# A change to a kernel

A Trainium2 kernel in raw Bass. Each change is traced through the code before it is run; then its result is given, and at the end why.

## The inputs

From the reference program:

~~~python
D_MODEL = 1024
BATCH = 1
SEQ = 512
DEPTH = 2
DEC_BATCH = 8
DEC_SEQ = 1
PAST_LEN = 2048
PAGE_SIZE = 128
N_AB_LAYERS = (DEPTH + 1) // 2
N_C_LAYERS = DEPTH // 2
FOX_HEADS = 4
FOX_DIM = 128
FOX_W = FOX_HEADS * FOX_DIM
Q_BLOCK = 128
GDN_HEADS = 4
GDN_DK = 128
GDN_DV = 128
GDN_QK_W = GDN_HEADS * GDN_DK
GDN_V_W = GDN_HEADS * GDN_DV
GDN_CONV_DIM = 2 * GDN_QK_W + GDN_V_W
CONV_W = 4
GDN_CHUNK = 64
AB_SPLITS = (FOX_W, 2 * FOX_W, 3 * FOX_W, 3 * FOX_W + FOX_HEADS,
             3 * FOX_W + FOX_HEADS + GDN_CONV_DIM,
             3 * FOX_W + FOX_HEADS + GDN_CONV_DIM + GDN_V_W,
             3 * FOX_W + FOX_HEADS + GDN_CONV_DIM + GDN_V_W + GDN_HEADS)
AB_IN = 3 * FOX_W + FOX_HEADS + GDN_CONV_DIM + GDN_V_W + 2 * GDN_HEADS
AB_MIX_W = FOX_W + GDN_V_W
RET_HEADS = 8
RET_DK = 128
RET_DV = 256
RET_QK_W = RET_HEADS * RET_DK
RET_V_W = RET_HEADS * RET_DV
RET_CHUNK = 128
C_IN = 2 * RET_QK_W + 2 * RET_V_W
ROPE_BASE = 10000.0
D_FF = 2816
EPS = 1e-6
~~~

The reference program's inputs, by name, type and shape:

~~~text
x_prompt: float32 [1, 512, 1024]
x_sample: float32 [8, 1, 1024]
cache_fox_k: float32 [1, 160, 128, 4, 128]
cache_fox_v: float32 [1, 160, 128, 4, 128]
cache_fox_logf: float32 [1, 160, 128, 4]
page_table: int32 [8, 16]
state_gdn_conv: float32 [1, 8, 3, 1536]
state_gdn_S: float32 [1, 8, 4, 128, 128]
state_ret_S: float32 [1, 8, 8, 128, 256]
norm_g: float32 [2, 3, 1024]
final_norm_g: float32 [1024]
ffn_w_gu: float32 [2, 2, 1024, 5632]
ffn_w_down: float32 [2, 2, 2816, 1024]
ab_w_in: float32 [1, 1024, 3596]
ab_w_out: float32 [1, 1024, 1024]
fox_b_f: float32 [1, 4]
gdn_conv_w: float32 [1, 4, 1536]
gdn_A_log: float32 [1, 4]
gdn_dt_bias: float32 [1, 4]
gdn_norm_g: float32 [1, 128]
c_w_in: float32 [1, 1024, 6144]
c_w_out: float32 [1, 2048, 1024]
ret_norm_g: float32 [1, 2048]
~~~

## The kernel

This version passes the check below. Parts that the changes do not touch are left out, as marked.

~~~python
from contextlib import ExitStack
import numpy as np
import concourse.bass as bass
from concourse import mybir
F32 = mybir.dt.float32
F32R = mybir.dt.float32r
I32 = mybir.dt.int32
ALU = mybir.AluOpType
ACT = mybir.ActivationFunctionType
AX = mybir.AxisListType.X
P = 128
D_MODEL, D_FF = 1024, 2816
# ... lines 13 to 25 left out
LEVELS = 7
NEG = -1e30
CONST_PARTS = [("ident", P), ("maskneg", P), ("incl", P), ("later", P),
               ("levels", LEVELS * P), ("rope", 2 * TOK), ("dmat", RET_HEADS * P), ("qdec", RET_HEADS * P),
               ("kdec", RET_HEADS), ("chunkdec", RET_HEADS), ("stepdec", RET_HEADS)]
CONST_AT = {}
# ... lines 32 to 35 left out
ROW_LOGF, ROW_GC, ROW_BETA, ROW_NEGC = 0, 32, 64, 96
def shape_constants():
# ... lines 38 to 40 left out
    def put(name, a):
        at, n = CONST_AT[name]
        c[:, at:at + n] = a.reshape(P, n)
# ... lines 44 to 47 left out
    lev = np.zeros((P, LEVELS, P), f)
    for n in range(LEVELS):
# ... lines 50 to 68 left out
class Steps:
    def __init__(self, sem, names):
        self.sem, self.names, self.next = sem, names, 0
        self.opened = 0
    def done(self, instruction, name):
        assert self.names[self.next % len(self.names)] == name, (name, self.names[self.next % len(self.names)])
        self.next += 1
        instruction.then_inc(self.sem, 1)
    def value(self, name, turn=0):
        return turn * len(self.names) + (self.names.index(name) + 1) + self.opened
    def turns(self, n):
        return len(self.names) * n + self.opened
def hold(engine, sem, value, least=1):
# ... lines 82 to 86 left out
def await_step(engine, steps, name, turn=0):
    hold(engine, steps.sem, steps.value(name, turn))
def trunk_program(nc, x_prompt, x_sample, cache_k, cache_v, cache_logf, page_table, state_conv, state_gdn, state_ret,
# ... lines 90 to 96 left out
    def at(name, shape, offset, dt=F32):
# ... lines 98 to 100 left out
    def new(name, shape, dt=F32, area="main"):
        offset = cursor[area]
        cursor[area] = offset + -(-4 * int(np.prod(shape[1:])) // 32) * 32
        return at(name, shape, offset, dt)
    with ctx:
        def sem(name):
            return ctx.enter_context(nc.semaphore(name))
# ... lines 108 to 144 left out
        def bank(b, n=512):
            return ACC[b // 2][:, b % 2, 0:n]
# ... lines 147 to 157 left out
        used = sem("used")
# ... lines 159 to 191 left out
        final_copied = Steps(sem("final_copied"), [f"tok{n}" for n in range(NBLK)] + ["sample"])
# ... lines 193 to 196 left out
        LEV = new("LEV", [P, LEVELS, P], area="ab")
        R = new("R", [P, TOK], area="ab")
# ... lines 199 to 210 left out
        cursor["fp"] = cursor["fs"] = cursor["gd"] = cursor["abwork"]
# ... lines 212 to 226 left out
        KPAGES = [at(f"KPAGES{n}", [P, 2, KBATCH, FOX_HEADS * P], a) for n, a in enumerate((mo_at, ring_at))]
        PROD = [at(f"PROD{n}", [P, KBATCH, FOX_HEADS * P], a + PAGES_BYTES) for n, a in enumerate((mo_at, ring_at))]
        CONVROWS = at("CONVROWS", [DEC * (CONV_W - 1), CONV_CH * P], mo_at + PAGES_BYTES * 3 // 2)
        TAILS = new("TAILS", [DEC + CONV_W - 1, CONV_CH * P], area="fp")
        PREV = new("PREV", [P, CONV_CH, DEC, CONV_W - 1], area="fp")
        VPAGES = at("VPAGES", [P, N_PAGES, FOX_HEADS * P], ring_at)
# ... lines 233 to 237 left out
        gate_dve = Steps(sem("gate_dve"), ["z", "az", "t", "g", "logf", "c", "negc"] + [f"gc{n}" for n in range(NBLK)]
                         + ["gcs", "rt", "rts"])
        gate_act = Steps(sem("gate_act"), ["fac", "e", "l", "beta"])
        gate_pe = Steps(sem("gate_pe"), ["rt"])
        fp_pe = Steps(sem("fp_pe"), ["ktok", "vtok", "score0", "score1", "score2", "score3", "turn0", "pv0",
                                     "turn1", "pv1", "turn2", "pv2", "turn3", "pv3"])
        fp_act = Steps(sem("fp_act"), ["q", "k", "v", "sel", "ktok", "exp0", "exp1", "exp2", "exp3", "pt0", "pt1",
                                       "pt2", "pt3", "hi"])
        fp_dve = Steps(sem("fp_dve"), ["vtok"] + [f"{w}{q}" for q in range(NBLK) for w in ("max", "neg")]
# ... lines 247 to 254 left out
        v_pool = Steps(sem("v_pool"), [f"{s}{w}" for s in range(2) for w in ("p2", "own", "add2", "p", "add", "fold")])
        v_pe = Steps(sem("v_pe"), [f"{s}{w}" for s in range(2) for w in ("raw", "folded")])
# ... lines 257 to 263 left out
        fs_pe = Steps(sem("fs_pe"), ["tok", "later", "total", "snew", "turn", "max", "den"])
        fs_act = Steps(sem("fs_act"), ["ktok", "vtok", "exp", "expn", "hi"])
        fs_dve = Steps(sem("fs_dve"), ["suf15"] + [f"suf{g}" for g in range(14, -1, -1)]
                       + ["addlater", "qk", "scale", "addcn", "sn", "mx", "mxc", "dg", "m", "sub", "subn", "dn", "den", "rinv",
                          "norm", "normn", "vn", "add", "lo"])
        AB_UNIT, AB_TILE = unit_at["ab_in"], tile_at["ab_in"]
        AB_FREE = AB_TILE + AB_CH + 1 + 4
        SCALE = float(P) ** -0.5
        GQ, GK, GV = AB_CONV, AB_CONV + 4, AB_CONV + 8
        NJ = GDN_HEADS * DEC
        GCH = [P, GDN_HEADS, P]
        (KTS, VTS, GAM, EG, KBT, QET, AT, ATS, ATTN, XI, XIT, T1, VB, KBE, KDE, WT, VNEW, STATE) = (
            new(n, GCH, area="gd") for n in ("KTS", "VTS", "GAM", "EG", "KBT", "QET", "AT", "ATS", "ATTN", "XI", "XIT",
                                             "T1", "VB", "KBE", "KDE", "WT", "VNEW", "STATE"))
        SS = new("SS", [P, NJ, P], area="gd")
        assert cursor["gd"] <= cursor["abwork"] + 4 * (2 * KD + AB_CONV) * TOK
        cursor["gs"] = cursor["abwork"]
        KQ = new("KQ", [P, NJ, 2], area="gs")
        KC, QKP, EGS, VN2, W1, W2 = (new(n, [P, GDN_HEADS, DEC], area="gs") for n in ("KC", "QKP", "EGS", "VN2", "W1", "W2"))
        BEQ = new("BEQ", [P, 3, NJ], area="gs")
        KTK, VTK = (new(n, [NJ, P], area="gs") for n in ("KTK", "VTK"))
        VBD = new("VBD", [NJ, 2, DEC, P], area="gs")
        ROWSEL_ONE, NORM_ROWS = 35, 64
        SQH = at("SQH", [P, 2 * GDN_HEADS, TOK], cursor["abwork"])
        SQO, NRM = (at(n, [P, GDN_HEADS, TOK], cursor["abwork"] + a) for n, a in (("SQO", 12 * 1024), ("NRM", 12 * 1024 + 4 * GDN_HEADS * TOK)))
        assert cursor["gs"] <= cursor["abwork"] + 12 * 1024
        def row_select(r):
            return ROWSEL[:, ROWSEL_ONE - r:ROWSEL_ONE - r + NORM_ROWS]
        KDC, EGC, BEGE = (new(n, [P, GDN_HEADS], area="ab") for n in ("KDC", "EGC", "BEGE"))
        tails_stored = sem("tails_stored")
        gdn_stored = sem("gdn_stored")
        convrows_in = sem("convrows_in")
        ss_in = sem("ss_in")
        gp_pe = Steps(sem("gp_pe"), ["prev", "tails"])
        gp_act = Steps(sem("gp_act"), ["prev", "tail0", "tail1", "tail2"])
        cv_dve = Steps(sem("cv_dve"), ["z", "p3", "s0", "p2", "s1", "p1", "s2", "w3"])
        cv_act = sem("cv_act")
        ln_act = Steps(sem("ln_act"), ["sqq", "sqk", "stdq", "stdk"])
        ln_pe = Steps(sem("ln_pe"), ["sum"] + [f"b{j}" for j in range(2 * GDN_HEADS)])
        ln_dve = Steps(sem("ln_dve"), ["inv"] + [f"mul{j}" for j in range(2 * GDN_HEADS)])
        gl_pe = Steps(sem("gl_pe"), ["gcb", "bb", "ktok", "vtok", "a", "qk"]
                      + ["t0"] + [f"{w}{n}" for n in range(1, LEVELS) for w in (("t", "x", "xt") if n < LEVELS - 1 else ("t", "xt"))]
# ... lines 306 to 313 stand in the diff
        gs_act = Steps(sem("gs_act"), ["egs", "beq", "kt", "vt"])
        gs_dve = Steps(sem("gs_dve"), ["kq0", "kq1", "kc", "qkp", "a1", "a2", "a3", "o1", "o2", "o3"]
                       + ["bd0", "bd1", "s0", "bd2", "s1", "bd3", "s2", "s3"])
        go_act = Steps(sem("go_act"), ["sq", "std", "hi"])
        go_pe = Steps(sem("go_pe"), ["sum"] + [f"b{j}" for j in range(GDN_HEADS)])
        go_dve = Steps(sem("go_dve"), ["inv"] + [f"norm{j}" for j in range(GDN_HEADS)] + ["gate", "lo"])
        FOX_PROBS = fs_dve.value("vn")
        FOX_END = fs_dve.value("lo")
        RCH = 2 * RET_HEADS
        RMOH = new("RMOH", [P, RCH, TOK], F32R, "ret")
        RGATE = at("RGATE", [P, RCH, TOK], cursor["ret"])
        RMOL = new("RMOL", [P, RCH, TOK], F32R, "ret")
        QB = [new(f"QB{i}", [P, TOK], area="ret") for i in range(2)]
        KB = [new(f"KB{i}", [P, TOK], area="ret") for i in range(2)]
        VBH = [new(f"VBH{i}", [P, 2, TOK], area="ret") for i in range(2)]
        VTK_R = new("VTK_R", [P, NBLK, RET_DV], area="ret")
        cursor["retc"] = max(cursor["retc"], cursor["ret"])
        ROPE = new("ROPE", [P, 2, TOK], area="retc")
        DMAT = new("DMAT", [P, RET_HEADS, P], area="retc")
        QDEC = new("QDEC", [P, RET_HEADS, P], area="retc")
        DECS = new("DECS", [P, 3, RET_HEADS], area="retc")
        KD_ = SQ[:, 0:SEQ].rearrange("p (n d) -> p n d", n=NBLK)
        def ring_tail(name, n, shape):
            assert 4 * int(np.prod(shape[1:])) <= 4 * (KH - KD) * P
            return at(name, shape, ring_at + 4 * (n * KH + KD) * P)
        SALL = [ring_tail(f"SALL{n}", n + 2, [P, RET_DV]) for n in range(NBLK)]
        SSR = new("SSR", [P, DEC, RET_DV], area="retc")
        VSC = new("VSC", [P, 2, DEC], area="retc")
        WSC = new("WSC", [P, 2, DEC], area="retc")
        QSD, QKR = (new(n, [P, DEC], area="retc") for n in ("QSD", "QKR"))
        KVT = ring_tail("KVT", 0, [DEC, 3 * P])
        ATT = TH
        KBLK = TH[0:DEC, 0:DEC // 2 * P].rearrange("j (b d) -> j b d", b=DEC // 2)
        ret_consts_in = sem("ret_consts_in")
        rp_act = Steps(sem("rp_act"), ["q", "k"])
        rp_dve = Steps(sem("rp_dve"), ["qc", "qs", "q", "kc", "ks", "k"])
        rm_pe = Steps(sem("rm_pe"), ["ktok", "v0", "v1", "a", "kv", "o", "cross", "mean", "tok", "var", "r0", "r1", "r2", "r3"])
        rm_act = Steps(sem("rm_act"), ["vt0", "vt1", "o0", "o1", "tk", "sq0", "sq1", "std", "si0", "hi0", "si1", "hi1"])
        rm_dve = Steps(sem("rm_dve"), ["kd", "att", "qd", "qsd", "qkp", "vsc", "s0", "s1", "s2", "s3", "ov", "os", "c0", "c1",
                                       "kb0", "ga0", "inv", "n0", "n1", "u0", "u1", "kb1", "g0", "lo0", "ga1", "u2", "u3", "g1", "lo1"])
        states_stepped = sem("states_stepped")
        rss_in = sem("rss_in")
        rss_stored = sem("rss_stored")
        rsp_stored = sem("rsp_stored")
        RU, RTILE = unit_at["ret_in"], tile_at["ret_in"]
# ... lines 359 to 367 left out
        OPENED = {"act": (gl_act,), "dve": (gl_dve,)}
        for group in OPENED.values():
# ... lines 370 to 380 left out
        def _(sp):
# ... lines 382 to 389 left out
            def load_up(f):
                w = w_gu[f // 2, f % 2].rearrange("(k p) c -> p k c", p=P)
                u0 = unit_at[f"up{f}"]
                with sp.Fori(0, KF // 2) as i:
                    for s in range(4):
                        col = (s % 2) * D_FF + P * (s // 2) + 2 * P * i
                        load_unit(u0 + 4 * i + s, (u0 + s) % 2, KD, w[:, :, bass.ds(col, P)])
            def load_down(f):
                w = w_down[f // 2, f % 2].rearrange("(s k p) c -> p s k c", p=P, k=KH)
                u0 = unit_at[f"down{f}"]
                with sp.Fori(0, KD // 2) as i:
                    for s in range(4):
                        load_unit(u0 + 4 * i + s, (u0 + s) % 2, KH,
                                  w[:, s % 2, :, bass.ds(2 * P * i + P * (s // 2), P)])
# ... lines 404 to 418 left out
            sp.dma_start(LEV[:, :, :], consts[:, c0:c0 + n].rearrange("p (l c) -> p l c", l=LEVELS)).then_inc(lev_in, 16)
            sp.dma_start(PT_SB[:, :], page_table.rearrange("b (o g) -> o (b g)", o=1)).then_inc(pt_in, 16)
            load_up(0)
            load_down(0)
# ... lines 423 to 425 left out
            for f0, turns, shift in ((AB_K, 1, 0), (AB_CONV, 2, FOX_HEADS)):
                with sp.Fori(0, turns) as i:
                    for m in range(8):
                        load_unit(AB_UNIT + f0 + 8 * i + m, (AB_UNIT + m) % 2, KD,
                                  abw[:, :, bass.ds(P * (f0 + m) + shift + 8 * P * i, P)])
                        if f0 == AB_K and m == 0:
                            sp.wait_ge(used, AB_UNIT + 2)
# ... lines 433 to 435 left out
            for at_col, c0, dst_sem in ((ROW_LOGF, 3 * 512, raw_in[slot]), (ROW_GC, 3588, small_in), (ROW_BETA, 3592, small_in)):
# ... lines 437 to 447 left out
            sp.dma_start(conv_sample[0][:, CONV_W - 2, :], TAILS[CONV_W - 1:, :]).then_inc(tails_stored, 16)
            sp.wait_ge(used, AB_UNIT + AB_CH + 3)
            with sp.Fori(0, FOX_HEADS) as h:
                for m in range(2):
                    load_keys(sp, 1, m, N_PAGES * (EARLY + m) + KBATCH * h, 4 * EARLY + 2 * h + m)
                await_step(sp, fp_act, "ktok", h)
                sp.dma_start(fk_prompt[0, 0].rearrange("(n p) h d -> p n h d", p=P)[:, :, bass.ds(h, 1), :]
                             .rearrange("p n a d -> p n (a d)"), KT).then_inc(fk_stored, 16)
                await_step(sp, fp_dve, "vtok", h)
                sp.dma_start(fv_prompt[0, 0].rearrange("(n p) h d -> p n h d", p=P)[:, :, bass.ds(h, 1), :]
                             .rearrange("p n a d -> p n (a d)"), VT).then_inc(fv_stored, 16)
            sp.wait_ge(fk_stored, 16 * FOX_HEADS + 16)
            sp.wait_ge(fv_stored, 16 * FOX_HEADS + 16)
            sp.wait_ge(tails_stored, 64)
            sp.wait_ge(sum_done, DEC * N_PAGES // KBATCH + 1)
            sp.wait_ge(fs_dve.sem, FOX_PROBS)
            for h in range(GDN_HEADS):
                sp.dma_start(SS[:, h * DEC:(h + 1) * DEC, :], state_gdn[0][:, h].rearrange("b k v -> k b v")).then_inc(ss_in, 16)
            with sp.Fori(0, NBLK) as c:
                for s in range(2):
                    last, turn = 1 - s, c if s == 1 else c - 1
                    for m, steps, name in ((2, v_pool, "add2"), (3, v_pe, "raw"), (s, v_pool, "add"), (last, v_pe, "folded")):
                        await_step(sp, steps, f"{last}{name}", turn)
                        for g in range(4 * m, 4 * m + 4):
                            page = sp.value_load(PT_SB[0:1, bass.ds(2 * N_PAGES * c + (N_PAGES * s + g), 1)], min_val=0, max_val=N_POOL - 1)
                            sp.dma_start(VPAGES[:, g, :], cache_v[0, bass.ds(page, 1)].rearrange("a t h d -> (a t) (h d)"))\
                              .then_inc(vpage_in[m], 16)
            abo = ab_out[0].rearrange("(k p) c -> p k c", p=P)
            def load_out(i):
                for s in range(2):
                    load_unit(unit_at["ab_out"] + 2 * i + s, (unit_at["ab_out"] + s) % 2, KD,
                              abo[:, :, bass.ds(2 * P * i + P * s, P)])
            sp.wait_ge(v_pe.sem, v_pe.value("1folded", NBLK - 1))
            load_out(0)
            sp.wait_ge(gl_dve.sem, gl_dve.value("s", NBLK - 1))
            store(gs_prompt[0, 0].rearrange("h k v -> k h v"), STATE[:, :, :])
            for h in range(GDN_HEADS):
                sp.wait_ge(gs_dve.sem, gs_dve.value(f"s{h}"))
                store(gs_sample[0][:, h].rearrange("b k v -> k b v"), SS[:, h * DEC:(h + 1) * DEC, :])
            sp.wait_ge(stored, 16 * stores[0])
            sp.sem_inc(gdn_stored, 1)
            with sp.Fori(1, KD // 2) as i:
# ... lines 490 to 504 stand in the diff
                first = ret_first(h)
                n = 0
                if parity is not None and not (isinstance(h, int) and h == RET_HEADS):
                    for col in (h * P, h * P + RET_HEADS * P, h * RET_DV + V0, h * RET_DV + V0 + P):
                        load_unit(RU + first + n, (RU + n) % 2, KD, cw[:, :, bass.ds(col, P)])
                        n += 1
                if not (isinstance(h, int) and h == 0):
                    for col in ((h - 1) * RET_DV + G0, (h - 1) * RET_DV + G0 + P):
                        load_unit(RU + first + n, (RU + n) % 2, KD, cw[:, :, bass.ds(col, P)])
                        n += 1
            ret_turns(sp, load_turn)
            co = c_out[0].rearrange("(s k p) c -> p s k c", p=P, k=KD)
            with sp.Fori(0, KD // 2) as i:
                for s in range(4):
                    load_unit(unit_at["ret_out"] + 4 * i + s, (unit_at["ret_out"] + s) % 2, KD,
                              co[:, s % 2, :, bass.ds(2 * P * i + P * (s // 2), P)])
            load_up(3)
            sp.wait_ge(rsp_stored, 16 * RET_HEADS + 16)
            sp.wait_ge(rss_stored, 16 * RET_HEADS + 16)
            load_down(3)
            sp.wait_ge(final_copied.sem, final_copied.value("tok3"))
            store(y_prompt[0].rearrange("(n p) d -> p n d", p=P), YTOK[:, :, :])
            sp.wait_ge(final_copied.sem, final_copied.value("sample"))
            store(y_sample.rearrange("b o d -> (b o) d"), YTOKS[:, :])
            sp.wait_ge(stored, 16 * stores[0])
        @block.gpsimd
        def _(pool):
            def split_unit(unit, slot, nk, raw_count):
                hold(pool, raw_in[slot], 16 * raw_count, 16)
                hold(pool, used, unit + 1)
                pool.tensor_tensor(WHI[:, slot, 0:nk, :], RAW[:, slot, 0:nk, :], ZERO[:, :].broadcast_to([P, nk, P]),
                                   ALU.add).then_inc(hi_split, 1)
                hold(pool, hi_split, unit + 1)
                pool.tensor_tensor(WLO[:, slot, 0:nk, :], RAW[:, slot, 0:nk, :], WHI[:, slot, 0:nk, :].bitcast(F32),
                                   ALU.subtract).then_inc(split, 1)
            def split_phase(name, nk, turns, body):
                u0 = unit_at[name]
                with pool.Fori(0, turns) as i:
                    for s in range(body):
                        split_unit(u0 + body * i + s, (u0 + s) % 2, nk, (body // 2) * i + (u0 + s) // 2 + 1)
            pool.sem_inc(split, 2)
            pool.memset(ZERO[:, :], 0.0).then_inc(zero_set, 1)
# ... lines 547 to 577 left out
            def split_turn(h, parity):
                first = ret_first(h)
                units = 4 if isinstance(h, int) and h == 0 else 2 if isinstance(h, int) and h == RET_HEADS else 6
                for n in range(units):
                    half_count = (RU + first + n) // 2 if isinstance(h, int) else 3 * h - 1 + (RU + n) // 2
                    split_unit(RU + first + n, (RU + n) % 2, KD, half_count + 1)
# ... lines 584 to 588 left out
        def _(pe):
            def project(unit, slot, nk, acc, hi, lo, k0=0, last=True, ready=None, late=None):
# ... lines 591 to 603 left out
                ins.then_inc(used, 1)
# ... lines 605 to 631 left out
            pe.sem_inc(used, 2)
# ... lines 633 to 636 left out
            for d in range(KD):
                if d >= 4:
                    pe.wait_ge(tile_free, d + 1)
                elif d == 3:
# ... lines 641 to 698 left out
            with pe.Fori(0, FOX_HEADS) as h:
# ... lines 700 to 712 left out
                def values(q):
                    await_step(pe, fp_act, f"pt{q}", h)
                    for k in range(q + 1):
                        ins = pe.matmul(bank(4)[:, q * P:(q + 1) * P], VT[:, k, :], PTR[:, q % 2, k, :], start=k == 0, stop=k == q)
                    fp_pe.done(ins, f"pv{q}")
# ... lines 718 to 726 left out
                for q in range(NBLK):
                    turn(q)
                    values(q)
# ... lines 730 to 754 left out
                for n in range(2):
                    ins = pe.matmul(ACC[1 + j % 3][:, n, 0:HALF], IDENT[0:NORM_ROWS, r:r + 1].broadcast_to([NORM_ROWS, P]),
                                    TA[0:NORM_ROWS, n * HALF:(n + 1) * HALF], start=True, stop=True)
                ln_pe.done(ins, f"b{j}")
            pe.wait_ge(ln_dve.sem, ln_dve.value(f"mul{2 * GDN_HEADS - 1}"))
            def per_head(b, left, right, start=True, stop=True):
                for h in range(GDN_HEADS):
                    ins = pe.matmul(bank(b)[:, h * P:(h + 1) * P], left(h), right(h), start=start, stop=stop)
                return ins
            with pe.Fori(0, NBLK) as c:
                def rows_of(c=c):
                    return R[:, bass.ds(c * P, P)]
                def values(s, part):
                    if part == "raw":
                        if s == 0:
                            hold(pe, vo_copied, c + 1)
                        hold(pe, vpage_in[3], 64 * (2 * c + s + 1), 64)
                        pages = range(3 * 4, 4 * 4)
                    else:
                        await_step(pe, v_pool, f"{s}fold", c)
                        pages = range(4 * s, 4 * s + 2)
                    for g in pages:
                        for h in range(FOX_HEADS):
                            probs = SC[:, bass.ds(2 * c + s, 1), g, h:h + 1].rearrange("p a c -> p (a c)") if part == "raw" else ONES[:, 0:1]
                            ins = pe.matmul(bank(7)[:, s * FOX_HEADS + h:s * FOX_HEADS + h + 1], VPAGES[:, g, h * P:(h + 1) * P], probs,
                                            start=s == 0 and g == 12 and h == 0, stop=part != "raw" and g == pages[-1],
                                            skip_group_check=True)
                    v_pe.done(ins, f"{s}{part}")
                await_turns(pe, gl_dve, c)
                await_turns(pe, gl_act, c)
                gl_pe.done(per_head(0, lambda h: IDENT[:, ROW_GC + h:ROW_GC + h + 1].broadcast_to([P, P]), lambda h: rows_of()), "gcb")
                gl_pe.done(per_head(1, lambda h: IDENT[:, ROW_BETA + h:ROW_BETA + h + 1].broadcast_to([P, P]), lambda h: rows_of()), "bb")
                values(0, "raw")
                await_step(pe, gl_act, "vts", c)
                for b, tile, name in ((2, KTS, "ktok"), (3, VTS, "vtok")):
                    for h in range(GDN_HEADS):
                        ins = pe.transpose(bank(b)[:, h * P:(h + 1) * P], tile[:, h, :], IDENT[:, :])
                    gl_pe.done(ins, name)
                await_step(pe, gl_dve, "kbt", c)
                gl_pe.done(per_head(4, lambda h: KTS[:, h, :], lambda h: KBT[:, h, :]), "a")
                gl_pe.done(per_head(5, lambda h: KTS[:, h, :], lambda h: PRJ[:, GQ + h, bass.ds(c * P, P)]), "qk")
                for n in range(LEVELS):
# ... lines 797 to 810 stand in the diff
                gl_pe.done(per_head(2, lambda h: KBE[:, h, :], lambda h: XIT[:, h, :]), "wt")
                await_step(pe, gl_act, "wt", c)
                gl_pe.done(per_head(3, lambda h: WT[:, h, :], lambda h: STATE[:, h, :]), "ws")
                await_step(pe, gl_dve, "vn", c)
                for h in range(GDN_HEADS):
                    pe.matmul(bank(4)[:, h * P:(h + 1) * P], STATE[:, h, :], QET[:, h, :], start=True, stop=False)
                    ins = pe.matmul(bank(4)[:, h * P:(h + 1) * P], VNEW[:, h, :], ATTN[:, h, :], start=False, stop=True)
                gl_pe.done(ins, "o")
                gl_pe.done(per_head(5, lambda h: KDE[:, h, :], lambda h: VNEW[:, h, :]), "s")
                values(1, "folded")
            pe.wait_ge(gl_dve.sem, gl_dve.value("s", NBLK - 1))
            pe.wait_ge(gl_act.sem, gl_act.value("o", NBLK - 1))
            pe.wait_ge(ss_in, 16 * GDN_HEADS)
            pe.wait_ge(gs_dve.sem, gs_dve.value("qkp"))
            for j in range(NJ):
                ins = pe.matmul(bank(0)[:, 2 * j:2 * j + 2], SS[:, j, :], KQ[:, j, :], start=True, stop=True)
            gs_pe.done(ins, "r")
            for k, row in ((0, ROW_BETA), (1, ROW_GC)):
                for h in range(GDN_HEADS):
                    pe.matmul(bank(1)[:, k * NJ + h * DEC:k * NJ + (h + 1) * DEC], IDENT[:, row + h:row + h + 1].broadcast_to([P, P]),
                              R[:, SEQ:TOK], start=True, stop=True)
            gs_pe.done(pe.matmul(bank(1)[:, 2 * NJ:3 * NJ], ONES[:, :], QKP[:, :, :].rearrange("p h b -> p (h b)"), start=True, stop=True), "bc")
            gs_pe.done(pe.transpose(bank(2)[0:NJ, 0:P], KC[:, :, :].rearrange("p h b -> p (h b)"), IDENT[:, :]), "kt")
            pe.wait_ge(gs_dve.sem, gs_dve.value("a3"))
            gs_pe.done(pe.transpose(bank(3)[0:NJ, 0:P], VN2[:, :, :].rearrange("p h b -> p (h b)"), IDENT[:, :]), "vt")
            pe.wait_ge(gs_act.sem, gs_act.value("vt"))
            for h in range(GDN_HEADS):
                pe.wait_ge(gs_dve.sem, gs_dve.value(f"bd{h}"))
                if h >= 2:
                    pe.wait_ge(gs_dve.sem, gs_dve.value(f"s{h - 2}"))
                for n in range(2):
                    ins = pe.matmul(ACC[2 + h % 2][:, n, :], KTK[:, :], VBD[:, h % 2, 4 * n:4 * n + 4, :].rearrange("j b d -> j (b d)"),
                                    start=True, stop=True)
                gs_pe.done(ins, f"up{h}")
            pe.wait_ge(go_act.sem, go_act.value("sq"))
            for j in range(GDN_HEADS):
                for n in range(2):
                    ins = pe.matmul(ACC[0][0:NORM_ROWS, n, 0:HALF], row_select(j), SQO[:, j, n * HALF:(n + 1) * HALF],
                                    start=j == 0, stop=j == GDN_HEADS - 1)
            go_pe.done(ins, "sum")
            pe.wait_ge(gs_dve.sem, gs_dve.value(f"s{GDN_HEADS - 1}"))
            pe.wait_ge(go_dve.sem, go_dve.value("inv"))
            for j in range(GDN_HEADS):
                if j >= 2:
                    pe.wait_ge(go_dve.sem, go_dve.value(f"norm{j - 2}"))
                for n in range(2):
                    ins = pe.matmul(ACC[2 + j % 2][:, n, 0:HALF], IDENT[0:NORM_ROWS, j:j + 1].broadcast_to([NORM_ROWS, P]),
                                    TA[0:NORM_ROWS, n * HALF:(n + 1) * HALF], start=True, stop=True)
                go_pe.done(ins, f"b{j}")
            pe.wait_ge(fs_dve.sem, FOX_END)
            with pe.Fori(0, KD // 2) as i:
                for s in range(2):
                    hold(pe, tile_free, tile_at["ab_out"] + 2 * i + s + 3)
                    project(unit_at["ab_out"] + 2 * i + s, (unit_at["ab_out"] + s) % 2, KD, s, MOH, MOL,
                            late=(FOX_HEADS, go_dve.sem, go_dve.value("lo")))
            up(1)
# ... lines 867 to 873 stand in the diff
                count = [0]
                def tile():
                    n = count[0]
                    count[0] += 1
                    hold(pe, tile_free, RTILE + first + n + 3)
                    project(RU + first + n, (RU + n) % 2, KD, n % 2, XH, XL, ready=(xl_ready, KD * 4 + 1))
                def turned(b, source, name):
                    for n in range(NBLK):
                        ins = pe.transpose(bank(b)[:, n * P:(n + 1) * P], source(n), IDENT[:, :])
                    rm_pe.done(ins, name)
                def update(n):
                    if n >= 2:
                        await_step(pe, rm_dve, f"u{n - 2}", g)
                    for b in range(2):
                        ins = pe.matmul(bank(6 + n % 2)[:, b * RET_DV:(b + 1) * RET_DV], KBLK[:, (2 * n + b) % (DEC // 2), :],
                                        KVT[:, P:3 * P], start=True, stop=True)
                    rm_pe.done(ins, f"r{n}")
                if not is_last:
                    tile()
                if is_first:
                    statistics(4)
                if not is_first:
                    hold(pe, tile_free, RTILE + first + 4)
                    await_step(pe, rp_dve, "k", g)
                    hold(pe, states_stepped, g + 1)
                    turned(4, lambda n: KB[o][:, n * P:(n + 1) * P], "ktok")
                    turned(5, lambda n: VBH[o][:, 0, n * P:(n + 1) * P], "v0")
                    turned(6, lambda n: VBH[o][:, 1, n * P:(n + 1) * P], "v1")
                    for n in range(NBLK):
                        ins = pe.matmul(bank(7)[:, n * P:(n + 1) * P], KB[o][:, n * P:(n + 1) * P], QB[o][:, n * P:(n + 1) * P],
                                        start=True, stop=True)
                    rm_pe.done(ins, "a")
                if not is_last:
                    tile()
                if not is_first:
                    await_step(pe, rm_dve, "att", g)
                    await_step(pe, rm_act, "vt1", g)
                    for n in range(NBLK):
                        ins = pe.matmul(bank(6 + n // 2)[:, (n % 2) * RET_DV:(n % 2 + 1) * RET_DV], KD_[:, n, :], VTK_R[:, n, :],
                                        start=True, stop=True)
                    rm_pe.done(ins, "kv")
                if not is_last:
# ... lines 916 to 976 left out
        def _(act):
# ... lines 978 to 1031 left out
            act.wait_ge(used, AB_UNIT + 2)
# ... lines 1033 to 1051 left out
            gate_act.done(act.activation(R[ROW_BETA:ROW_BETA + 4, :], TH[ROW_BETA:ROW_BETA + 4, :], ACT.Exp), "beta")
# ... lines 1053 to 1108 left out
            with act.Fori(0, NBLK) as c:
                def chunk_of(first):
                    return PRJ[:, first:first + GDN_HEADS, bass.ds(c * P, P)]
                await_turns(act, gl_dve, c)
                gl_act.done(act.activation(KTS[:, :, :], chunk_of(GK), ACT.Copy), "kts")
                gl_act.done(act.activation(VTS[:, :, :], chunk_of(GV), ACT.Copy), "vts")
                await_step(act, gl_dve, "gd", c)
                gl_act.done(act.activation(GAM[:, :, :], GAM[:, :, :], ACT.Exp), "gam")
                gl_act.done(act.activation(EG[:, :, :].rearrange("p h i -> p (h i)"), bank(0), ACT.Exp), "eg")
                gl_act.done(act.activation(KDC[:, :], KDC[:, :], ACT.Exp), "kdc")
                gl_act.done(act.activation(EGC[:, :], RT[:, bass.ds(c, 1), ROW_GC:ROW_GC + 4].rearrange("p a h -> p (a h)"), ACT.Exp), "egc")
                for n in range(1, LEVELS):
# ... lines 1121 to 1128 left out
                await_step(act, v_pe, "1folded", c)
# ... lines 1130 to 1155 left out
            act.wait_ge(ret_consts_in, 64)
# ... lines 1157 to 1211 left out
        def _(dve):
# ... lines 1213 to 1227 left out
            def update(name, scale, per_chunk=2):
                u0, r = unit_at[name], UPDATE[name]
                clear_squares(r)
                with dve.Fori(0, KD // 2) as i:
                    for s in range(2):
                        d = 2 * i + s
                        hold(dve, used, u0 + per_chunk * d + per_chunk + 2)
# ... lines 1235 to 1242 left out
            def up(f):
                t0, u0 = tile_at[f"up{f}"], unit_at[f"up{f}"]
                with dve.Fori(0, KF // 2) as i:
                    for s in range(2):
                        t = t0 + 4 * i + 2 * s
                        n = KF * f + 2 * i + s
                        hold(dve, used, u0 + 4 * i + 2 * s + 3)
                        dve.tensor_tensor(halves(TA[:, :]), ACC[2 * s][:, :, 0:HALF], halves(RSTD[:, :]),
                                          ALU.mult).then_inc(tile_free, 1)
                        hold(dve, used, u0 + 4 * i + 2 * s + 4)
# ... lines 1253 to 1295 left out
            def take(f, s):
                hold(dve, used, AB_UNIT + f + 3)
# ... lines 1298 to 1321 left out
            dve.wait_ge(used, AB_UNIT + AB_CH + 3)
# ... lines 1323 to 1441 left out
            chain(dve.tensor_tensor(SN[:, :, :], SN[:, :, :], DEN[:, :, :], ALU.mult), "normn")
            chain(dve.tensor_tensor(OT[:, :, :].rearrange("p h b -> p b h"), by_head(AB_V), SN[:, :, :], ALU.mult), "vn")
            dve.wait_ge(ln_act.sem, ln_act.value("stdk"))
            ln_dve.done(dve.reciprocal(TA[0:NORM_ROWS, :], TA[0:NORM_ROWS, :]), "inv")
            for j in range(2 * GDN_HEADS):
                dve.wait_ge(ln_pe.sem, ln_pe.value(f"b{j}"))
                x = halves(PRJ[:, GQ + j, :])
                ln_dve.done(dve.tensor_tensor(x, ACC[1 + j % 3][:, :, 0:HALF], x, ALU.mult), f"mul{j}")
            dve.wait_ge(tails_stored, 64)
            dve.wait_ge(ln_dve.sem, ln_dve.value(f"mul{2 * GDN_HEADS - 1}"))
            dve.wait_ge(lev_in, 16)
            dve.memset(STATE[:, :, :], 0.0).then_inc(state_clear, 1)
            dve.wait_ge(state_clear, 1)
            with dve.Fori(0, NBLK) as c:
                def flat(tile):
                    return tile[:, :, :].rearrange("p h i -> p (h i)")
                def heads_of(b):
                    return bank(b).rearrange("p (h i) -> p h i", h=GDN_HEADS)
                def column(row, h):
                    return RT[:, bass.ds(c, 1), row + h:row + h + 1].rearrange("p a h -> p (a h)")
                def same(a):
                    return a[:, None, :].broadcast_to(GCH)
                await_step(dve, gl_pe, "gcb", c)
                gl_dve.done(dve.tensor_copy(XI[:, :, :], same(IDENT)), "xi")
                gl_dve.done(dve.tensor_copy(XIT[:, :, :], same(IDENT)), "xit")
                for h in range(GDN_HEADS):
                    ins = dve.tensor_scalar(GAM[:, h, :], bank(0)[:, h * P:(h + 1) * P], column(ROW_GC, h), 0.0, ALU.subtract, ALU.min)
                gl_dve.done(ins, "dt")
                gl_dve.done(dve.tensor_tensor(KDC[:, :], heads_of(0)[:, :, P - 1:P].rearrange("p h a -> p (h a)"),
                                              RT[:, bass.ds(c, 1), ROW_GC:ROW_GC + 4].rearrange("p a h -> p (a h)"), ALU.subtract), "gd")
                await_step(dve, gl_act, "gam", c)
                gl_dve.done(dve.tensor_tensor(GAM[:, :, :], GAM[:, :, :], same(INCL), ALU.mult), "gamm")
                await_step(dve, gl_pe, "bb", c)
                await_step(dve, gl_act, "kts", c)
                gl_dve.done(dve.tensor_tensor(KBT[:, :, :], heads_of(1), KTS[:, :, :], ALU.mult), "kbt")
                await_step(dve, gl_act, "eg", c)
                gl_dve.done(dve.tensor_tensor(QET[:, :, :], PRJ[:, GQ:GQ + GDN_HEADS, bass.ds(c * P, P)], EG[:, :, :], ALU.mult), "qet")
                await_step(dve, gl_pe, "a", c)
                await_step(dve, gl_dve, "gamm", c)
                gl_dve.done(dve.tensor_tensor(AT[:, :, :], heads_of(4), GAM[:, :, :], ALU.mult), "at")
                await_step(dve, gl_pe, "qk", c)
                gl_dve.done(dve.tensor_tensor(ATTN[:, :, :], heads_of(5), GAM[:, :, :], ALU.mult), "attn")
# ... lines 1484 to 1499 stand in the diff
                await_step(dve, gl_dve, "ats0", c)
                gl_dve.done(dve.tensor_tensor(flat(XIT), flat(XIT), flat(ATS), ALU.subtract), "xt0")
                await_step(dve, gl_pe, "t0", c)
# ... lines 1503 to 1509 stand in the diff
                        await_step(dve, gl_pe, f"x{n}", c)
                        gl_dve.done(dve.tensor_tensor(flat(XI), flat(XI), bank(5), ALU.subtract), f"x{n}")
                    await_step(dve, gl_pe, f"xt{n}", c)
                    gl_dve.done(dve.tensor_tensor(flat(XIT), flat(XIT), bank(0), ALU.subtract), f"xt{n}")
                await_step(dve, gl_pe, "ws", c)
                await_step(dve, gl_act, "u", c)
                gl_dve.done(dve.tensor_tensor(flat(VNEW), flat(VNEW), bank(3), ALU.subtract), "vn")
                await_step(dve, gl_pe, "s", c)
                for h in range(GDN_HEADS):
                    ins = dve.scalar_tensor_tensor(out=STATE[:, h, :], in0=STATE[:, h, :], scalar=EG[:, h, P - 1:P],
                                                   in1=bank(5)[:, h * P:(h + 1) * P], op0=ALU.mult, op1=ALU.add)
                gl_dve.done(ins, "s")
            dve.wait_ge(vo_copied, NBLK + 1)
            chain(dve.tensor_tensor(OS[:, :, :], OS[:, :, :], OT[:, :, :], ALU.add), "add")
            dve.wait_ge(fs_act.sem, fs_act.value("hi"))
            chain(dve.tensor_tensor(MOL[:, 0:FOX_HEADS, SEQ:TOK], OS[:, :, :],
                                    MOH[:, 0:FOX_HEADS, SEQ:TOK].bitcast(F32), ALU.subtract), "lo")
            dve.wait_ge(gl_act.sem, gl_act.value("o", NBLK - 1))
            dve.wait_ge(gl_dve.sem, gl_dve.value("s", NBLK - 1))
            def new_tokens(chunk):
                return PRJ[:, chunk:chunk + GDN_HEADS, SEQ:TOK]
            def grid(a):
                return a.rearrange("p (h b) -> p h b", h=GDN_HEADS)
            def chain_g(ins, name):
                gs_dve.done(ins, name)
                dve.wait_ge(gs_dve.sem, gs_dve.value(name))
            kq = KQ[:, :, :].rearrange("p (h b) n -> p h b n", h=GDN_HEADS)
            chain_g(dve.tensor_copy(kq[:, :, :, 0], new_tokens(GK)), "kq0")
            chain_g(dve.tensor_copy(kq[:, :, :, 1], new_tokens(GQ)), "kq1")
            chain_g(dve.tensor_copy(KC[:, :, :], new_tokens(GK)), "kc")
            chain_g(dve.tensor_tensor(QKP[:, :, :], new_tokens(GK), new_tokens(GQ), ALU.mult), "qkp")
            dve.wait_ge(gs_act.sem, gs_act.value("beq"))
            read = bank(0, 2 * NJ).rearrange("p (h b n) -> p h b n", h=GDN_HEADS, n=2)
            chain_g(dve.tensor_tensor(W1[:, :, :], read[:, :, :, 0], EGS[:, :, :], ALU.mult), "a1")
            chain_g(dve.tensor_tensor(W1[:, :, :], new_tokens(GV), W1[:, :, :], ALU.subtract), "a2")
            chain_g(dve.tensor_tensor(VN2[:, :, :], W1[:, :, :], grid(BEQ[:, 0, :]), ALU.mult), "a3")
            chain_g(dve.tensor_tensor(W1[:, :, :], read[:, :, :, 1], EGS[:, :, :], ALU.mult), "o1")
            chain_g(dve.tensor_tensor(W2[:, :, :], VN2[:, :, :], grid(BEQ[:, 2, :]), ALU.mult), "o2")
            chain_g(dve.tensor_tensor(new_tokens(GQ), W1[:, :, :], W2[:, :, :], ALU.add), "o3")
            dve.wait_ge(gs_act.sem, gs_act.value("vt"))
            def own_rows(h):
                if h >= 2:
# ... lines 1552 to 1584 left out
            dve.wait_ge(ret_consts_in, 64)
            def ret_turn(h, p):
# ... lines 1587 to 1589 left out
                def scaled(n, out):
                    hold(dve, used, RU + first + n + 3)
                    dve.tensor_tensor(halves(out), ACC[n % 2][:, :, 0:HALF], halves(RSTD[:, :]), ALU.mult).then_inc(tile_free, 1)
                def rotate(out, factor, name):
                    rp_dve.done(dve.scalar_tensor_tensor(out=out[:, :], in0=TA[:, :], scalar=factor, in1=ROPE[:, 0, :],
                                                         op0=ALU.mult, op1=ALU.mult), f"{name}c")
                    await_step(dve, rp_act, name, h)
                    rp_dve.done(dve.scalar_tensor_tensor(out=TB[:, :], in0=TB[:, :], scalar=factor, in1=ROPE[:, 1, :],
# ... lines 1598 to 1614 left out
                def gate_tile(v, n):
                    hold(dve, used, RU + first + n + 3)
# ... lines 1617 to 1632 left out
                if not is_first:
                    await_step(dve, rm_pe, "a", g)
                    rm_dve.done(dve.tensor_scalar(KD_[:, :, :].rearrange("p n d -> p (n d)"), bank(4), decay(0), None, ALU.mult), "kd")
# ... lines 1636 to 1723 left out
~~~

## The check

Each version is built for the chip and then run in the instruction-level simulator with its race detector on. The run must end, and the outputs must be finite and agree with the reference within bounds. A version can fail by a data race, a semaphore race, a deadlock, NaN or inf, wrong values, a read of memory that it has not written, or a refusal by the build. The simulator fills memory that was never written with NaN and refuses most reads of bytes that still belong to an earlier tile. The race detector takes semaphore waits and drains, with what follows from them, as order. Queue order serves between TensorE's matmuls and transposes, except in the row-tile case below; on another engine it does not order a compute instruction's write after an earlier compute instruction's read, whatever the distance. It also counts as data races, when nothing orders them, two engines on one PSUM bank and 32-partition quadrant, reads included; two matmuls from different row tiles of one tiling mode into one bank and quadrant; and two Pool instructions in which different Q7 cores both read or both write the same 16 partitions, the cores being counted from each operand's start partition. A wait on an engine's compute instruction covers its earlier compute instructions. Most reads of SBUF or PSUM bytes last written under another tensor's name are refused, padding included.

## Change 1, to the kernel above

~~~diff
--- before.py
+++ after.py
@@ -306,8 +306,9 @@
                       + ["u", "wt", "ws", "o", "s"])
         gl_act = Steps(sem("gl_act"), ["kts", "vts", "gam", "eg", "kdc", "egc"] + [f"t{n}" for n in range(1, LEVELS)]
                        + ["u", "wt", "o"])
-        gl_dve = Steps(sem("gl_dve"), ["xi", "xit", "dt", "gd", "gamm", "kbt", "qet", "at", "attn", "bege", "vb", "kbe", "kd"]
-                       + ["ats0", "xt0", "ats1", "x0"] + [w for n in range(1, LEVELS) for w in ([f"ats{n + 1}", f"x{n}", f"xt{n}"] if n < LEVELS - 1 else [f"xt{n}"])]
+        gl_dve = Steps(sem("gl_dve"), ["xi", "xit", "dt", "gd", "gamm", "kbt", "qet", "at", "attn", "bege", "ats0", "xt0", "ats1", "x0"]
+                       + [w for n in range(1, LEVELS) for w in {1: ["vb"], 2: ["kbe"], 3: ["kd"]}.get(n, [])
+                          + ([f"ats{n + 1}", f"x{n}", f"xt{n}"] if n < LEVELS - 1 else [f"xt{n}"])]
                        + ["vn", "s"])
         state_clear = sem("state_clear")
         gs_pe = Steps(sem("gs_pe"), ["r", "bc", "kt", "vt"] + [f"up{h}" for h in range(GDN_HEADS)])
@@ -490,15 +491,14 @@
                 load_out(i)
             load_up(1)
             load_down(1)
-            load_up(2)
-            load_down(2)
             for tile, name in ((ROPE, "rope"), (DMAT, "dmat"), (QDEC, "qdec")):
                 c0, n = CONST_AT[name]
                 n = int(np.prod(tile.shape[1:]))
-                sp.wait_ge(used, RU + 2)
                 sp.dma_start(tile[:, :, :], consts[:, c0:c0 + n].rearrange("p (a c) -> p a c", a=tile.shape[1])).then_inc(ret_consts_in, 16)
             c0, _ = CONST_AT["kdec"]
             sp.dma_start(DECS[:, :, :], consts[:, c0:c0 + 3 * RET_HEADS].rearrange("p (a c) -> p a c", a=3)).then_inc(ret_consts_in, 16)
+            load_up(2)
+            load_down(2)
             cw = c_in[0].rearrange("(k p) c -> p k c", p=P)
             V0, G0 = 2 * RET_HEADS * P, 2 * RET_HEADS * P + RET_HEADS * RET_DV
             def load_turn(h, parity):
@@ -797,14 +797,15 @@
                     await_step(pe, gl_dve, f"x{n - 1}" if n else "ats0", c)
                     gl_pe.done(per_head(6, lambda h: ATS[:, h, :], lambda h: XI[:, h, :]), f"t{n}")
                     if n == 0:
-                        values(0, "folded")
                         continue
                     await_step(pe, gl_act, f"t{n}", c)
                     await_step(pe, gl_dve, f"xt{n - 1}", c)
                     if n < LEVELS - 1:
                         gl_pe.done(per_head(5, lambda h: XIT[:, h, :], lambda h: T1[:, h, :]), f"x{n}")
                     gl_pe.done(per_head(0, lambda h: T1[:, h, :], lambda h: XIT[:, h, :]), f"xt{n}")
-                    if n == 3:
+                    if n == 2:
+                        values(0, "folded")
+                    elif n == 4:
                         values(1, "raw")
                 await_step(pe, gl_dve, f"xt{LEVELS - 1}", c)
                 gl_pe.done(per_head(1, lambda h: XIT[:, h, :], lambda h: VB[:, h, :]), "u")
@@ -867,7 +868,6 @@
             down("down1", HH, HL, KH, 2, (h_ready, KF + 1))
             up(2)
             down("down2", HH, HL, KH, 2, (h_ready, 2 * KF + 1))
-            pe.wait_ge(ret_consts_in, 64)
             def ret_turn(h, p):
                 first, is_first, is_last = ret_first(h), isinstance(h, int) and h == 0, isinstance(h, int) and h == RET_HEADS
                 g, o = h - 1, 1 - p
@@ -1484,16 +1484,10 @@
                 await_step(dve, gl_act, "egc", c)
                 gl_dve.done(dve.tensor_tensor(BEGE[:, :], RT[:, bass.ds(c, 1), ROW_BETA:ROW_BETA + 4].rearrange("p a h -> p (a h)"),
                                               EGC[:, :], ALU.mult), "bege")
-                for h in range(GDN_HEADS):
-                    ins = dve.tensor_scalar(VB[:, h, :], bank(3)[:, h * P:(h + 1) * P], column(ROW_BETA, h), None, ALU.mult)
-                gl_dve.done(ins, "vb")
-                await_step(dve, gl_dve, "bege", c)
-                for h in range(GDN_HEADS):
-                    ins = dve.tensor_scalar(KBE[:, h, :], bank(2)[:, h * P:(h + 1) * P], BEGE[:, h:h + 1], None, ALU.mult)
-                gl_dve.done(ins, "kbe")
-                for h in range(GDN_HEADS):
-                    ins = dve.tensor_scalar(KDE[:, h, :], bank(2)[:, h * P:(h + 1) * P], KDC[:, h:h + 1], None, ALU.mult)
-                gl_dve.done(ins, "kd")
+                def by_token(tile, b, factor, name):
+                    for h in range(GDN_HEADS):
+                        ins = dve.tensor_scalar(tile[:, h, :], bank(b)[:, h * P:(h + 1) * P], factor(h), None, ALU.mult)
+                    gl_dve.done(ins, name)
                 def blocks(n):
                     gl_dve.done(dve.tensor_tensor(ATS[:, :, :], AT[:, :, :], same(LEV[:, n, :]), ALU.mult), f"ats{n}")
                 blocks(0)
@@ -1503,7 +1497,14 @@
                 await_step(dve, gl_dve, "xt0", c)
                 blocks(1)
                 gl_dve.done(dve.tensor_tensor(flat(XI), flat(XI), bank(6), ALU.subtract), "x0")
+                await_step(dve, gl_dve, "bege", c)
                 for n in range(1, LEVELS):
+                    if n == 1:
+                        by_token(VB, 3, lambda h: column(ROW_BETA, h), "vb")
+                    elif n == 2:
+                        by_token(KBE, 2, lambda h: BEGE[:, h:h + 1], "kbe")
+                    elif n == 3:
+                        by_token(KDE, 2, lambda h: KDC[:, h:h + 1], "kd")
                     await_step(dve, gl_pe, f"t{n}", c)
                     if n < LEVELS - 1:
                         blocks(n + 1)
~~~

### Trace

1. The hunks in the diff's order.
 - `gl_dve` names: "vb", "kbe", "kd" leave the place after "bege" and go to the starts of level trips 1, 2, 3.
 - SP: `load_up(2)` and `load_down(2)` move below the four constant DMAs; `sp.wait_ge(used, RU + 2)` goes. This touches ROPE, DMAT, QDEC, DECS and `ret_consts_in`.
 - PE level loop: `values(0, "folded")` moves from n = 0 to n = 2, and `values(1, "raw")` from n = 3 to n = 4. This touches bank 7, VPAGES and `v_pe`.
 - PE: `pe.wait_ge(ret_consts_in, 64)` goes.
 - DVE: three products become `by_token`, with the same operands (banks 3 and 2; VB, KBE, KDE).
 - DVE: the "bege" wait moves before the level loop; the products are called at n = 1, 2, 3.

2. Does the order of names still match the calls? `Steps.done` asserts it. The new list runs ..., "attn", "bege", "ats0", "xt0", "ats1", "x0", then n = 1: "vb", "ats2", "x1", "xt1"; n = 2: "kbe", "ats3", "x2", "xt2"; n = 3: "kd", "ats4", "x3", "xt3"; n = 5: "ats6", "x5", "xt5"; n = 6: "xt6"; then "vn", "s".
 The code issues "bege", `blocks(0)`, "xt0", `blocks(1)`, "x0", then `by_token`, `blocks(n + 1)`, x, xt. These agree. Three names left and three returned, so `turns(n)` and the value of "s" do not move.

3. Are the inputs of the moved products ready? VB reads bank 3 ("vtok"). DVE has awaited `gl_pe` "qk", which follows "ktok", "vtok" and "a", so both transposes are covered. KDC was written by ACT at "kdc"; DVE awaited "egc", the next step of `gl_act`, which covers it. BEGE is written by DVE itself. The Trainium skill's Vector engine page warns that a same-engine read after a write needs a semaphore, and `await_step(dve, gl_dve, "bege", c)` stands before the loop and hence before "kbe" at n = 2.

4. Do banks 2 and 3 now collide with another writer? At n = 1 DVE reads bank 3 while PE works on banks 6, 5 and 0. At n = 2 and 3 it reads bank 2 while PE is on 6, 5, 0 or 7. PE next writes bank 2 at "wt" and bank 3 at "ws", both after `await_step(pe, gl_dve, f"xt{LEVELS - 1}", c)`. "xt6" follows "kd", and a wait on an engine's compute instruction covers its earlier compute instructions. The PSUM page's bank × quadrant rule is met by those waits.

5. Do the consumers of VB, KBE, KDE still wait? "u" reads VB and "wt" reads KBE, both after "xt6". "s" reads KDE after "vn", later still. For the next chunk, DVE overwrites VB only after "gcb" of c + 1, which PE issues behind chunk c's "u", "wt" and "s".
 KDC is rewritten at "gd" of c + 1: is this after chunk c's "kd" read on the same DVE? PE issues that "gcb" after `await_turns(pe, gl_dve, c)`, counting all of DVE's earlier turn; DVE awaits it. Closed through PE, without queue order.

6. Level handshakes. PE at n = 1 awaits "x0"; "ats1" precedes "x0", so ATS is written. At n = 3 it awaits "x2", after "ats3". At n = 6 it awaits "x5", after "ats6". DVE rewrites ATS by `blocks(n + 1)` only after `t{n}`. Placing "vb" before the wait on t1 delays DVE but makes it wait for nothing that depends on it. No cycle.

7. The moved `values` calls. `v_pe` expects "0raw", "0folded", "1raw", "1folded". PE issues "0raw" before the transposes, "0folded" at n = 2, "1raw" at n = 4 and "1folded" at the end. The order holds; n = 0 still `continue`s, and 2 and 4 each occur once.
 Can "1raw" starve? It needs `vpage_in[3]` at 64 × (2c + 2). SP in trip s = 1 loads m = 3 after "0raw" of turn c, before its m = 0 load that awaits "0folded". "0folded" is awaited by PE only for `v_pool` "0fold". Pool's lines are left out, but the PE order of V steps is unchanged, so only their interleaving with level matmuls differs; the printed level waits depend on DVE and ACT, not on V. ACT's "1folded" wait still comes behind the same last call.

8. Bank 7 flags. Only s = 0, g = 12, h = 0 has `start`. Columns 4 to 7 at "1raw" find clear bits and overwrite, then "1folded" accumulates. The skill's PSUM page gives that behaviour for a clear bit. Order within the bank is unchanged, and bank 7 is not a level bank.

9. The constants now land during down1's tail and stay through up2 and down2. Do their bytes overlap HH or HL? The area's first offset is left out. `cursor["retc"] = max(cursor["retc"], cursor["ret"])` bears on it. Growth of "ret", with TOK = 520: RMOH and RMOL 2 × 33,280 = 66,560; QB and KB 8,320; VBH 8,320; VTK_R 4,096; total 87,296 bytes. HH and HL, at KF = 22 chunks each, would be 2 × 45,760 = 91,520 bytes if unsplit. A separate "retc" cursor joined by `max` fits an area set past something longer than "ret", such as a hidden buffer. That is consistent with constants outside HH and HL, though the printed lines do not prove it.

10. Are older users of those bytes, the AB and GDN tiles, done? SP itself waits `stored` for the state stores. By the end of `load_down(1)` SP has passed raw slots freed by splits of late down1 units, which hang on `used`, so PE is well past ab_out. PE's ab_out waits `FOX_END` and `go_dve` "lo", and up1 needs DVE's `tile_free`. The left-out load_unit body holds the exact waits; the chain through `used` is printed in `split_unit`.

11. Who lost a wait on `ret_consts_in`? PE's operands in the retention turn include KB, QB, VBH, KD_, VTK_R, KBLK, KVT: none of these is a constant tile. ACT and DVE keep `wait_ge(ret_consts_in, 64)`, and four DMAs still give 64. Whether Pool reads DECS is in left-out lines. Constant loads precede later unit loads on SP and wait for nothing themselves, so no hang arises there.

12. Weighing. The reordered products and V steps close by "qk", "bege", "xt6" and `await_turns`. The riskiest new access is the early DMA into ROPE, DMAT, QDEC and DECS; the line that speaks for it is the `max` over "retc". No printed line leads to a failure, so the forecast is that the version passes, with the left-out offset as the remaining doubt.

Verdict before the run: it passes the check (chance of passing: 80 in 100).

### Result

The version failed with a data race.

~~~text
RaceCondition: Single-core race (core 0)
READ(AT_121) without proper synchronization with prior op WRITE(AT_121) which is DVE instruction #490, but this READ is only synchronized with DVE instructions through #488.
Prior Instruction I-13250 : DVE TensorTensor wait:S[gl_dve]>=R[DVE_tmp_13247] out=[dt.float32@AT_121_set:[[512, 128], [1, 512]]] in=[dt.float32@ACC2_set:[[1024, 128], [1, 512]], dt.float32@GAM_117_set:[[512, 128], [1, 512]]] op=AluOpType.mult  update:S[gl_dve]++1
Current Instruction I-13267 : DVE TensorTensor out=[dt.float32@ATS_122_set:[[512, 128], [1, 512]]] in=[dt.float32@AT_121_set:[[512, 128], [1, 512]], dt.float32@LEV_82_set:[[896, 128], [0, 4], [1, 128]]] op=AluOpType.mult  update:S[gl_dve]++1
~~~

## Trying a fix

The message names two DVE instructions. The prior one, #490, is step "at", which writes AT from ACC2 (bank 4) and GAM. The current one multiplies AT by LEV into ATS, and its LEV operand starts at level 0, so it is `blocks(0)`. DVE is synchronized with itself only through #488. Counting back, #489 is "qet" and #488 is "kbt", which PE awaited before "a". In the old code `await_step(dve, gl_dve, "bege", c)` stood before "kbe" and so before `blocks(0)`. It therefore covered "at" as well. The change moved it below "x0", where it serves "kbe" only. A repair has to supply a DVE wait or an explicit drain reaching "at" before `blocks(0)`. Waiting for "at" names the operand that is read. The other moved or later self-reads are covered: "ats0" covers XIT, "xt0" covers XI, and "bege" covers BEGE.

~~~diff
--- before.py
+++ after.py
@@ -1491,4 +1491,5 @@
                 def blocks(n):
                     gl_dve.done(dve.tensor_tensor(ATS[:, :, :], AT[:, :, :], same(LEV[:, n, :]), ALU.mult), f"ats{n}")
+                await_step(dve, gl_dve, "at", c)
                 blocks(0)
                 await_step(dve, gl_dve, "ats0", c)
~~~

The wait for "at" stands between the write of AT and its first read, and it counts a DVE step already issued, so it cannot deadlock. No step name or count changes, and later `blocks` calls come after stronger waits. The remaining risk is a second fault that this one hid: the early DMAs into ROPE, DMAT, QDEC and DECS rest on a left-out area offset, and Pool's use of DECS is not printed. Passing is still likely. Chance of passing: 83 in 100.

The patched version passed the check.

The run confirms that ordering `blocks(0)` after "at" clears the fault, and no second one shows; the patched version was not run on a chip. The wait is a cure that keeps the change whole, and orders only what the read of AT needs. Moving the "bege" wait back above `blocks(0)` would have served too. It is redundant where it stands now, since the self-wait on "ats0" already covers "bege".

## Why change 1 failed

The rule that decides the case is that on the Vector engine a read after a write needs a semaphore wait or a drain that reaches the write, here a DVE self-wait. It comes from the check and its message, and the Trainium skill's Vector engine page supports it. That page also measured that one intervening DVE op removes the stale read. Here "attn" and "bege" intervene, so a trn2 chip is likely unharmed by this pair.

The trace in hindsight. Step 3's own statements hold, but it stopped short. It quoted the rule and then tested it only for BEGE: `await_step(dve, gl_dve, "bege", c)` "stands before the loop and hence before "kbe" at n = 2". It did not ask what else that wait had ordered at its old place. Between the old and new places stand `blocks(0)`, "xt0", `blocks(1)` and "x0". Taking their operands in turn shows AT read in `blocks(0)`, with no wait printed between the two that reaches its writer.

Step 6 followed the ATS handshakes but never the AT operand of the same line. Step 12's "No printed line leads to a failure" was therefore false: the write of AT, `blocks(0)` and the waits between them are all printed. Step 2's run of names skipped n = 4 ("ats5", "x4", "xt4"), without consequence. Step 11's list of PE's operands omits IDENT, XH and XL, among others, also without consequence, since the four moved DMAs load none of them.

Step 9 left the early constant DMAs unproved, and step 12 held them as the riskiest access. The patched version keeps them and passes, so the simulator found no fault in them. The V-step and bank checks likewise name no fault that the result contradicts.

To carry over. When a same-engine semaphore wait moves later, take every operand of the instructions it passes over and find what still orders it after its last writer and, where it is written, after its earlier readers, including steps earlier than the one the wait names.
